# A change to a kernel

A Trainium2 kernel in Tile. Each change is traced through the code before it is run; then its result is given, and at the end why.

## The inputs

From the reference program:

~~~python
D_MODEL = 1024
BATCH = 1
SEQ = 1024
DEPTH = 1
DEC_BATCH = 1
DEC_SEQ = 32
PAST_LEN = 1024
CHUNK = 64
D_ATT = D_MODEL // 2
D_SSM = D_MODEL // 2
D_MIX = D_ATT + D_SSM
N_HEADS = D_ATT // 64
HEAD_DIM = 64
SSM_GROUP = 16
N_SSM_GROUPS = D_SSM // SSM_GROUP
STATE_DIM = 64
Q_BLOCK = 128
EPS = 1e-6
D_IN = 4 * D_ATT + 2 * D_SSM
kernel_name = 'hymba_s5_stickbreaking_stream_step'
~~~

The reference program's inputs, by name, type and shape:

~~~text
x_prompt: float32 [1, 1024, 1024]
x_sample: float32 [1, 32, 1024]
cache_k: float32 [1, 1, 1024, 8, 64]
cache_v: float32 [1, 1, 1024, 8, 64]
state_ssm_re: float32 [1, 1, 32, 64]
state_ssm_im: float32 [1, 1, 32, 64]
ln_g: float32 [1, 1024]
w_in: float32 [1, 1024, 3072]
ssm_a_re: float32 [1, 32, 64]
ssm_a_im: float32 [1, 32, 64]
ssm_log_dt: float32 [1, 32]
ssm_b_re: float32 [1, 32, 64, 16]
ssm_b_im: float32 [1, 32, 64, 16]
ssm_c_re: float32 [1, 32, 16, 64]
ssm_c_im: float32 [1, 32, 16, 64]
ssm_d: float32 [1, 512]
w_glu: float32 [1, 512, 512]
b_glu: float32 [1, 512]
g_att: float32 [1, 512]
g_ssm: float32 [1, 512]
w_out: float32 [1, 1024, 1024]
final_g: float32 [1024]
~~~

## The kernel

This version passes the check below. Parts that the changes do not touch are left out, as marked.

~~~python
import math
from contextlib import ExitStack
import concourse.bass as bass
import concourse.tile as tile
from concourse import mybir
from concourse._compat import with_exitstack
F32 = mybir.dt.float32
F32R = mybir.dt.float32r
BF = mybir.dt.bfloat16
I32 = mybir.dt.int32
AF = mybir.ActivationFunctionType
OP = mybir.AluOpType
D = 1024
TP = 1024
TS = 32
T = TP + TS
H = 8
KT = D // 128
EPS = 1e-6
TC = [(0, 256), (256, 384), (640, 416)]
NM = 416
NCH = 133
NB = 134
NK = 25
RSS = 47
RSW = 60
LEAD = 1
WARM = 9
SQP = ()
SQD = 0
WL = {1: ((1, slice(0, 1)),), 2: ((0, slice(1, 3)), (1, slice(1, 3))), 4: ((0, slice(3, 8)),), 5: ((1, slice(3, 8)),)}
PREP = [("w", 1, slice(0, 1)), ("x", 1), ("w", 0, slice(1, 3)), ("w", 1, slice(1, 3)), ("x", 2), ("p", 3), ("s", 0), ("x", 3), ("w", 0, slice(3, 5)), ("p", 3), ("x", 4), ("w", 1, slice(3, 5)), ("s", 1), ("p", 4), ("x", 5), ("w", 0, slice(5, 8)), ("s", 2), ("p", 5), ("x", 6), ("w", 1, slice(5, 8)), ("x", 7), ("l", 4), ("l", 5), ("p", 60), ("s", 3), ("s", 4), ("s", 5), ("s", 6), ("s", 7)]
PST = 44
TMB = 2
WDVE = 8
OY = 2000.0
OZ = 3000.0
PUT = 1
WAIT = {'md': (0, 0, 4, 2), 'Tm': (10, 14, 7, 8), 'ud': (1, 1, 2, 5), 'ul': (2, 1, 1, 1), 'yd': (1, 2, 2, 2), 'yj': (5, 0, 2, 3), 'W': (5, 2, 1, 1), 'U': (8, 6, 3, 10), 'b': (2, 1, 1, 1), 'S': (1, 1, 1, 1), 'V': (1, 1, 1, 1), 'glu': (11, 11, 10), 'T': (1, 1, 1, 1), 'y': (17, 10, 16, 14), 'gate': (10, 10, 10, 11)}
MAGIC = 12582912.0
TURN = 6.2831845
NEG = -1e30
CW = 1057
RATIO = (2.15, 1.2, 1.35, 1.05, 1.6, 0.7, 1.55, 0.95)
LAG = 2
GPW = (128, 256, 384, 512, 640, 896, 1024)
ST = 2
DY = 1800.0
WY = 500.0
WSTEP = {(1, 1): 0, (2, 1): 256, (2, 5): 512}
DEC = [(2, 1, 3), (3, 0, 1)]
EARLY = (0,)
ORDER = [f"{n}{m}" for n in "us" for m in range(4)] + [f"g{p}" for p in EARLY] + ["q0", "k0", "v0"]
# ... lines 54 to 59 left out
def hymba_step(ctx, tc, xT, xn, w_in, ln_g, kcT, vc, w_glu, b_glu, w_out, g_att, g_ssm, final_g,
# ... lines 61 to 63 left out
    const = ctx.enter_context(tc.tile_pool(name="const", bufs=1))
    big = ctx.enter_context(tc.tile_pool(name="big", bufs=1))
    wst = ctx.enter_context(tc.tile_pool(name="wst", bufs=2))
    dram = ctx.enter_context(tc.tile_pool(name="dram", bufs=1, space=bass.MemoryType.DRAM))
    psum = ctx.enter_context(tc.tile_pool(name="psum", bufs=1, space=bass.MemoryType.PSUM))
    ctx.enter_context(tc.manual_schedule())
    def pt(tag, n):
        return psum.tile([128, 512], F32, name=tag, tag=tag, bufs=n)
    def p_pj():
        return pt("pj", 2)
    def p_z():
        return pt("z", 2)
    def p_tr():
        return pt("tr", 2)
    def p_pv():
        return pt("pv", 2)
    def act(out, in_, f=AF.Copy, **kw):
        nc.scalar.activation(out, in_, f, **kw)
    def tt(out, a, b, op, eng=None):
        (eng or nc.vector).tensor_tensor(out, a, b, op)
    def ts(out, a, s1, s2, o1, o2=None, eng=None):
        if o2 is None:
            (eng or nc.vector).tensor_scalar(out, a, s1, None, o1)
        else:
            (eng or nc.vector).tensor_scalar(out, a, s1, s2, o1, o2)
    lng = const.tile([128, KT], F32, name="lng")
    xh = big.tile([128, KT, T], F32R, name="xh")
    xl = big.tile([128, KT, T], F32R, name="xl")
    raw_t, hi_t, lo_t = {}, {}, {}
    NWC = 24
    def w_load(ci):
        r = wst.tile([128, KT // 2, 128], F32, name="w_raw")
        nc.scalar.dma_start(r, w_in[ci // 2][:, KT // 2 * (ci % 2):KT // 2 * (ci % 2 + 1)])
        raw_t[ci] = r
    def w_split(ci, eng=None):
        if ci % 2 == 0:
            hi_t[ci // 2] = wst.tile([128, KT, 128], F32R, name="w_hi")
            lo_t[ci // 2] = wst.tile([128, KT, 128], F32R, name="w_lo")
        c = slice(KT // 2 * (ci % 2), KT // 2 * (ci % 2 + 1))
        h, l = hi_t[ci // 2][:, c], lo_t[ci // 2][:, c]
        act(h, raw_t[ci])
        tt(l, raw_t.pop(ci), h, OP.subtract, eng or nc.gpsimd)
    U0, GS0 = 0, 4
    V, QK, GA = [[ORDER.index(f"{a}{p}") for p in range(4)] for a in ("v", "q", "g")]
    ident = const.tile([128, 128], F32, name="ident")
    identb = const.tile([128, 128], BF, name="identb")
    maskb = const.tile([128, 160], BF, name="maskb")
    ones = const.tile([128, 1], F32, name="ones")
    nc.vector.memset(ones, 1.0)
    mhalf = const.tile([128, 1], F32, name="mhalf")
    nc.vector.memset(mhalf, -0.5)
    gatt = const.tile([128, 4], F32, name="gatt")
    gssm = const.tile([128, 4], F32, name="gssm")
    bglu = const.tile([128, 4], F32, name="bglu")
    rsA = const.tile([128, 9], F32, name="rsA")
    rsS = const.tile([128, 9], F32, name="rsS")
    Q = {}
    def open_pair0():
        p0 = ctx.enter_context(tc.tile_pool(name="p0", bufs=1))
        Q["A"] = p0.tile([128, TP], F32R, name="qA")
        Q["K"] = p0.tile([128, TP], F32R, name="kA")
        qB[0] = p0.tile([128, TP], F32R, name="qB0")
        kB[0] = p0.tile([128, TP], F32R, name="kB0")
        Q["KL"] = p0.tile([128, TP], F32R, name="kLA")
        kL[0] = p0.tile([128, TP], F32R, name="kL0")
        nc.gpsimd.memset(Q["KL"][64:128].bitcast(F32), 0.0)
        nc.gpsimd.memset(kL[0][0:64].bitcast(F32), 0.0)
        vS[0] = p0.tile([128, 8, 256], F32R, name="vS0")
        for nm in ("BDh", "BDl"):
            Q[nm] = p0.tile([128, 4, 128], F32R, name=nm)
            nc.gpsimd.memset(Q[nm].bitcast(F32), 0.0)
        Q["KSh"] = p0.tile([128, 4, TS], F32R, name="KSh")
        Q["KSl"] = p0.tile([128, 4, TS], F32R, name="KSl")
        Q["p"] = p0
    qB, kB, kL, vS = {}, {}, {}, {}
    kvst = ctx.enter_context(tc.tile_pool(name="kvst", bufs=2))
    ssm_d = dram.tile([128, 4, T], F32, name="ssm_d")
    att_d = dram.tile([128, 4, T], F32, name="att_d")
    gs_d = dram.tile([128, 4, T], F32, name="gs_d")
    tga_d = dram.tile([128, 4, T], F32, name="tga_d")
    yp_d = dram.tile([T, D], F32, name="yp_d")
    vs_d = dram.tile([TS, 4, 128], F32, name="vs_d")
    def rsqrt(out, src, inv_n, t1, t2):
        g = nc.gpsimd
        ts(t1, src, inv_n, EPS, OP.mult, OP.add, g)
        tt(out, t1, mhalf[:t1.shape[0]].to_broadcast(list(t1.shape)), OP.pow, g)
        tt(t2, out, out, OP.mult, g)
        tt(t2, t2, t1, OP.mult, g)
        ts(t2, t2, -0.5, 1.5, OP.mult, OP.add, g)
        tt(out, out, t2, OP.mult, g)
    def sums(rs, sq):
        pp = p_tr()
        s_, a_, b_ = rsc, rst[:, 0], rst[:, 1]
        nc.vector.memset(s_, 1.0)
        for b in range(9):
            n = min(128, T - 128 * b)
            nc.tensor.matmul(pp[:n, b:b + 1], sq[:, 128 * b:128 * b + n], ones,
                             start=True, stop=True)
        nc.vector.tensor_copy(s_[:, 0:8], pp[:, 0:8])
        nc.vector.tensor_copy(s_[0:TS, 8:9], pp[0:TS, 8:9])
        rsqrt(rs, s_, 1.0 / 512, a_, b_)
    s2 = ExitStack()
    ss = s2.enter_context(tc.tile_pool(name="ss", bufs=1))
    pin = ss.tile([128, 3, 16], F32, name="pin")
    mds = [dram.tile([256, 128], F32, name=f"md{i}") for i in range(2)]
    zz = ss.tile([128, 128], F32, name="zz", tag="WT")
    nc.vector.memset(zz, 0.0)
    xTr = xT.rearrange("(k p) t -> p k t", p=128)
    rsx = const.tile([128, T], F32, name="rsx")
    xin = tc.tile_pool(name="xin", bufs=1, side="right")
    xp = xin.__enter__()
    def x_split(k, c=slice(0, T)):
        act(xh[:, k, c], xr[k][:, c], scale=lng[:, k:k + 1])
        nc.vector.scalar_tensor_tensor(xl[:, k, c], xr[k][:, c], lng[:, k:k + 1], xh[:, k, c], OP.mult, OP.subtract)
    def x_sq(k):
        act(xr[k], xr[k], AF.Square)
        if 0 < k < 4:
            tt(xr[0], xr[0], xr[k], OP.add, nc.gpsimd)
        elif k > 4:
            tt(xr[4], xr[4], xr[k], OP.add)
        if k == 7:
            tt(xr[0], xr[0], xr[4], OP.add)
    rsc = const.tile([128, 9], F32, name="rsc")
    rst = const.tile([128, 2, 9], F32, name="rst")
    def x_rs():
# ... lines 189 to 197 left out
        for i, (t0, n) in enumerate(TC):
# ... lines 199 to 203 left out
            act(rsx[:, t0:t0 + n], pb[:, :n])
            done.add(f"rs{i}")
            yield 3 if i == 0 else 1
    def blk(b):
        return min(128, T - 128 * b), slice(128 * b, min(T, 128 * b + 128))
    w01 = [ss.tile([128, KT, 128], F32, name="w01", tag="U", bufs=2) for _ in range(2)]
    def w01_load(c, k, eng=None):
        (eng or nc.sync).dma_start(w01[c][:, k], w_in[c][:, k])
    def w01_split(c, k):
        act(hi_t[c][:, k], w01[c][:, k])
        tt(lo_t[c][:, k], w01[c][:, k], hi_t[c][:, k], OP.subtract)
    P = ss.tile([128, 24, 16], F32, name="P")
    PW = ss.tile([128, 2, 16, 9], F32, name="PW")
    n_p = [0]
    def pv():
        n_p[0] += 1
        return P[:, n_p[0] - 1]
    def stt(out, a, sc, b_, o1, o2):
        nc.vector.scalar_tensor_tensor(out, a, sc, b_, o1, o2)
    def exp_(out, x, t1, t2):
# ... lines 224 to 240 left out
        ki = ss.tile([128, 16], I32, name="ki")
# ... lines 242 to 246 left out
    are, aim, ldt = pin[:, 0], pin[:, 1], pin[:, 2]
    dt, mag, ang, fr, fi, w1, w2, w3, phi, den, x1, x2, sn, cs_, ar1 = [pv() for _ in range(15)]
    def params_a():
        nc.gpsimd.memset(PW[:, 0, :, 0:1], 1.0)
        nc.gpsimd.memset(PW[:, 1, :, 0:1], 0.0)
        yield from exp_(dt, ldt, w1, w2)
        tt(ang, aim, dt, OP.mult)
        yield
# ... lines 255 to 269 left out
        yield
        yield from exp_(mag, w3, w1, w2)
        for src in (mag, m8, m8):
            tt(m8, src, src, OP.mult)
# ... lines 274 to 285 left out
    def some(n):
        for _ in range(n):
            next(pa, None)
    xr = [xp.tile([128, T], F32, name=f"xr{k}") for k in range(KT)]
    for c in range(2):
        hi_t[c] = wst.tile([128, KT, 128], F32R, name="w_hi")
        lo_t[c] = wst.tile([128, KT, 128], F32R, name="w_lo")
# ... lines 293 to 308 left out
    cst = ss.tile([128, 160], F32, name="cst", tag="V", bufs=2)
# ... lines 310 to 321 left out
    for o in PREP:
# ... lines 323 to 330 left out
        else:
            w_load(o[1])
    tasks, done = [], set()
    now = [0]
    def spawn(g):
        tasks.append([0, g])
    def tick():
        now[0] += 1
        for t in list(tasks):
            w = t[0]
            if (w not in done) if isinstance(w, str) else (w > now[0]):
                continue
            try:
                w = next(t[1])
            except StopIteration:
                tasks.remove(t)
                continue
            t[0] = w if isinstance(w, str) else now[0] + w
    def p_c():
        n_b[0] += 1
        return p_pv() if n_b[0] % 3 == 2 else p_pj()
    def after(f, m):
        if m >= 0:
            yield f"{f}{m}"
    n_b = [0]
    later = []
    def run_later():
        for f in list(later):
            f[0] -= 1
            if f[0] <= 0:
                later.remove(f)
                f[1]()
# ... lines 363 to 406 left out
    def put(dst, src):
        later.append([PUT, lambda: nc.sync.dma_start(dst, src)])
    def scaled(i, t0, n, ps, st):
        o = st.tile([128, NM], F32, name="kv_out")
        tt(o[:, :n], ps[:, :n], rsx[:, t0:t0 + n], OP.mult)
        return o
    def flush():
        while later:
            run_later()
# ... lines 416 to 449 left out
    def split_v(p, st):
        def evac(i, t0, n, ps):
            vo = scaled(i, t0, n, ps, st)
            put(vT_out[p * 128:(p + 1) * 128, t0:t0 + n], vo[:, :n])
            def fin():
# ... lines 455 to 463 left out
                if m < n:
                    e = pp[0:TS, nb * 128:(nb + 1) * 128]
                    vn = st.tile([128, NM], F32, name="kv_out")
# ... lines 467 to 470 left out
    def silu(i, t0, n, ps, st, dst):
        zo = scaled(i, t0, n, ps, st)
        sg = st.tile([128, NM], F32, name="kv_out")
        act(sg[:, :n], zo[:, :n], AF.Sigmoid)
        tt(sg[:, :n], sg[:, :n], zo[:, :n], OP.mult)
        put(dst[:, t0:t0 + n], sg[:, :n])
    def ga_evac(p, st):
        def evac(i, t0, n, ps):
            silu(i, t0, n, ps, st, tga_d[:, p])
        return evac
    def stack_v(dst, src):
        for hh in range(2):
            act(dst[:, :, 192 * hh:192 * hh + 64], src[:, :, 64 * hh:64 * hh + 64])
        for hh in range(2):
            tt(dst[:, :, 64 + 64 * hh:128 + 64 * hh], src[:, :, 64 * hh:64 * hh + 64],
               dst[:, :, 192 * hh:192 * hh + 64], OP.subtract)
    def drain(g):
        for _ in g:
            pass
    with ExitStack() as s1:
        Y1 = {}
        def open_y1():
            nc.vector.tensor_copy(identb, ident)
            nc.vector.tensor_copy(maskb, cst)
            xin.__exit__(None, None, None)
            y1 = s1.enter_context(tc.tile_pool(name="y1", bufs=1, side="right"))
            Y1["y"] = y1.tile([128, 4, T], F32, name="y_nat")
            Y1["p"] = y1
            done.add("open")
        h0t = ss.tile([128, 2, 16], F32, name="h0t")
        nc.sync.dma_start(h0t, h0)
        bm = ss.tile([128, 2, 16, 16], F32, name="bm", tag="Y")
        nc.sync.dma_start(bm, bmat)
        dst = ss.tile([128, 32], F32, name="dst")
        nc.sync.dma_start(dst, dsk)
        kidx = ss.tile([128, NK], F32, name="kidx")
        nc.sync.dma_start(kidx, consts_in[:, 288:288 + NK])
        gp = nc.gpsimd
        hpi = ss.tile([128, 1], F32, name="hpi")
        nc.vector.memset(hpi, math.pi / 2)
        def sincos(s_out, c_out, u, t1):
            act(s_out, u, AF.Sin, scale=TURN)
            stt(t1, u, -1.0, u, OP.mult, OP.min)
            act(c_out, t1, AF.Sin, scale=TURN, bias=hpi)
        def cms(ore, oim, ar, ai, br, bi, t, eng=None, conj=False):
            for o, a, b, c, d, f in ((ore, ar, br, ai, bi, conj), (oim, ar, bi, ai, br, not conj)):
                tt(o, a, b, OP.mult, eng)
                yield
                tt(t, c, d, OP.mult, eng)
                yield
                tt(o, o, t, OP.add if f else OP.subtract, eng)
                yield
        def cm(*a):
            for _ in cms(*a):
                pass
        def cmw(out, a, s, b, t):
            n = out.shape[1] // 2
            tt(t, s, b[:, n:3 * n], OP.mult)
            yield
            tt(out, a, b[:, 0:2 * n], OP.mult)
            yield
            tt(out, out, t, OP.add)
            yield
        def cmr(out, a, b, t, conj=False):
            r = [a[:, i:i + 1].to_broadcast(list(b.shape)) for i in range(2)]
            tt(t, r[1], b[:, ::-1], OP.mult)
            yield
            tt(out, r[0], b, OP.mult)
            yield
            for i in range(2):
                tt(out[:, i], out[:, i], t[:, i], OP.add if conj == (i == 0) else OP.subtract)
                yield
        bb = ss.tile([128, 2, 16, 16], F32, name="bb")
        fin = ss.tile([128, 4, 16], F32, name="fin")
        def params_b():
            tt(x1, are, are, OP.mult)
            tt(x2, aim, aim, OP.mult)
            tt(den, x1, x2, OP.add)
            nc.vector.reciprocal(den, den)
            sincos(sn, cs_, phi, x1)
            tt(PW[:, 0, :, 1], mag, cs_, OP.mult)
            tt(PW[:, 1, :, 1], mag, sn, OP.mult)
        def params_c():
            t9 = ss.tile([128, 16, 8], F32, name="t9", tag="Ms")
            for s in (1, 2, 4):
                br = PW[:, 0, :, s:s + 1].to_broadcast([128, 16, s])
                bi = PW[:, 1, :, s:s + 1].to_broadcast([128, 16, s])
                cm(PW[:, 0, :, s + 1:2 * s + 1], PW[:, 1, :, s + 1:2 * s + 1],
                   PW[:, 0, :, 1:s + 1], PW[:, 1, :, 1:s + 1], br, bi, t9[:, :, :s])
        def params_d():
            yield "pb"
            ai1 = PW[:, 1, :, 1]
            ts(ar1, PW[:, 0, :, 1], -1.0, None, OP.add)
            tt(x1, ar1, are, OP.mult)
            tt(x2, ai1, aim, OP.mult)
            tt(sn, ai1, are, OP.mult)
            tt(cs_, ar1, aim, OP.mult)
            tt(x1, x1, x2, OP.add)
            tt(x2, sn, cs_, OP.subtract)
            tt(fr, x1, den, OP.mult)
            tt(fi, x2, den, OP.mult)
            tb = ss.tile([128, 16, 16], F32, name="tb", tag="tW")
            frb = fr[:, :, None].to_broadcast([128, 16, 16])
            fib = fi[:, :, None].to_broadcast([128, 16, 16])
            for _ in cms(bb[:, 0], bb[:, 1], bm[:, 0], bm[:, 1], frb, fib, tb):
                yield 1
            done.add("pd")
        M = {m: {} for m in range(4)}
        RT = ss.tile([128, 2, 16, NK], F32, name="RT")
        def angles():
            u = ss.tile([128, 16, NK], F32, name="ang_u", tag="E")
            v = ss.tile([128, 16, NK], F32, name="ang_v", tag="W")
            sb = [128, 16, NK]
            kb = kidx[:, None, :].to_broadcast(sb)
            yield "pa"
            tt(v, kb, p8[:, :, None].to_broadcast(sb), OP.mult)
            yield 1
            ts(v, v, MAGIC, MAGIC, OP.add, OP.subtract)
            yield 1
            tt(u, kb, ph[:, :, None].to_broadcast(sb), OP.mult)
            yield 1
            tt(u, u, v, OP.subtract)
            yield 1
            tt(v, kb, pl[:, :, None].to_broadcast(sb), OP.mult)
            yield 1
            tt(u, u, v, OP.add)
            yield 1
            ts(u, u, 0.5, -0.5, OP.min, OP.max)
            yield 1
            sincos(RT[:, 1], RT[:, 0], u, v)
            params_b()
            done.add("pb")
            yield 2
            params_c()
            done.add("pc")
        def s_tables(m):
            z = M[m]
            g = slice(4 * m, 4 * m + 4)
            yield from after("V", m - 1)
            yield from after("T", m - 1)
            cb = ss.tile([128, 2, 4, 32], F32, name="cb")
            nc.sync.dma_start(cb, cbd[:, :, g])
            cv = ss.tile([128, 3, 4, 16], F32, name="cv")
            nc.sync.dma_start(cv[:, 0:2], cvec[:, :, g])
            ts(cb[:, 1], cb[:, 1], -1.0, None, OP.mult, None, gp)
            ts(cv[:, 1], cv[:, 1], -1.0, None, OP.mult, None, gp)
            gp.tensor_copy(cv[:, 2], cv[:, 0])
            yield "pc"
            Pm = ss.tile([128, 5, 4, 9], F32, name="Pm")
            act(Pm[:, 0:2], PW[:, 0:1, g].to_broadcast([128, 2, 4, 9]))
            act(Pm[:, 2], PW[:, 1, g], scale=-1.0)
            act(Pm[:, 3], PW[:, 1, g])
            act(Pm[:, 4], PW[:, 1, g], scale=-1.0)
            sh = [128, 8, 8, 16]
            def two(t, i, c=None):
                a = t[:, i:i + 2].rearrange("p r q k -> p (r q) k")
                return (a if c is None else a[:, :, c][:, :, ::-1])[..., None].to_broadcast(sh)
            def three(t):
                return t.rearrange("p r q c -> p (r q) c")[:, :, None, :].to_broadcast([128, 12, 8, 16])
            yield "pd"
            Bm = ss.tile([128, 3, 4, 16], F32, name="Bm")
            act(Bm[:, 0:2], bb[:, :, g])
            act(Bm[:, 2], bb[:, 0, g])
            W = ss.tile([128, 2, 4, 8, 16], F32, name="W")
            t = ss.tile([128, 8, 8, 16], F32, name="tW")
            for _ in cmw(W.rearrange("p r q j c -> p (r q) j c"), two(Pm, 0, slice(0, 8)),
                         two(Pm, 2, slice(0, 8)), three(Bm), t):
                yield 1
            z.update(cb=cb, W=W)
            done.add(f"W{m}")
            FT = ss.tile([128, 3, 4, 8], F32, name="FT")
            act(FT[:, 0:2], RT[:, 0:1, g, 16:24].to_broadcast([128, 2, 4, 8]))
            act(FT[:, 2], RT[:, 1, g, 16:24], scale=-1.0)
            NR = ss.tile([128, 2, 4, 16], F32, name="NR")
            act(NR, RT[:, :, g, 0:16])
            if m == 0:
                yield "rs2"
            yield from after("S", m - 2)
            rot = z["rot"] = ss.tile([128, 2, 4, NB], F32, name="rot", bufs=2)
            ro = rot.rearrange("p r q n -> p (r q) n")[:, :, 0:128].rearrange("p q (a b) -> p q a b", b=16)
            s4 = [128, 4, 8, 16]
            for r, f in ((0, FT[:, 2]), (1, RT[:, 1, g, 16:24])):
                tt(t[:, 4 * r:4 * r + 4], f[..., None].to_broadcast(s4),
                   RT[:, 1 - r, g, None, 0:16].to_broadcast(s4), OP.mult)
                yield 1
            tt(ro, two(FT, 0), NR.rearrange("p r q k -> p (r q) k")[:, :, None, :].to_broadcast(sh), OP.mult)
            yield 1
            tt(ro, ro, t, OP.add)
            yield 1
            act(rot[:, :, :, 128], RT[:, :, g, 24])
            act(rot[:, :, :, 129:NB], RT[:, :, g, 0:5])
            dec = z["dec"] = ss.tile([128, 4, NB], F32, name="dec", bufs=2)
            act(dec, m8[:, g][:, :, None].to_broadcast([128, 4, NB]))
            gp.memset(dec[:, :, 0:1], 0.0)
            gp.memset(dec[:, :, 129:130], 0.0)
            done.add(f"rot{m}")
            yield from after("Y", m - 2)
            V = z["V"] = ss.tile([128, 2, 4, 8, 16], F32, name="V", bufs=2)
            for _ in cmw(V.rearrange("p r q j c -> p (r q) j c"), two(Pm, 0, slice(1, 9)),
                         two(Pm, 3, slice(1, 9)), three(cv), t):
                yield 1
            done.add(f"V{m}")
        def s_mats(m):
            z = M[m]
            yield f"W{m}"
            yield WAIT["W"][m]
            yield from after("B", m - 1)
            W, cb = z["W"], z["cb"]
            WT = ss.tile([128, 2, 4, 128], F32, name="WT")
            for r in range(2):
                pp = p_tr()
                for a in range(4):
                    nc.tensor.transpose(pp[:, a * 128:(a + 1) * 128],
                                        W[:, r, a].rearrange("p j c -> p (j c)"), ident)
                act(WT[:, r], pp.rearrange("p (a b) -> p a b", a=4))
                yield 1
            pm = p_tr()
            for a in range(4):
                o = pm[:, a * 32:(a + 1) * 32]
                nc.tensor.matmul(o, W[:, 0, a].rearrange("p j c -> p (j c)"), cb[:, 0, a],
                                 start=True, stop=False)
                nc.tensor.matmul(o, W[:, 1, a].rearrange("p j c -> p (j c)"), cb[:, 1, a],
                                 start=False, stop=True)
            Ms = ss.tile([128, 16, 8], F32, name="Ms")
            act(Ms, pm[:, :128].rearrange("p (g c) -> p c g", c=16))
            yield 1
            dd = ss.tile([128, 16, 8], F32, name="dd")
            rr = slice(96, 128)
            tt(dd[rr], ident[rr, 112:128][:, :, None].to_broadcast([32, 16, 8]),
               dst[rr, 8 * m:8 * m + 8][:, None, :].to_broadcast([32, 16, 8]), OP.mult)
            tt(Ms[rr], Ms[rr], dd[rr], OP.add)
            md = mds[m % 2]
            if WAIT["md"][m]:
                yield WAIT["md"][m]
            nc.sync.dma_start(md[0:128], Ms.rearrange("p c g -> p (c g)"))
            z["WT"] = WT
            done.add(f"T{m}")
            yield from after("Y", m - TMB)
            yield "open"
            Tm = Y1["p"].tile([128, 8, 128], F32, name="Tm", bufs=TMB)
            if WAIT["Tm"][m]:
                yield WAIT["Tm"][m]
            nc.sync.dma_start(Tm, bass.AP(tensor=md.tensor, offset=md.offset,
                                          ap=[[2048, 8], [128, 16], [2048, 8], [1, 128]]))
            z["Tm"] = Tm
            done.add(f"M{m}")
        def u_store(m, uj):
            if WAIT["ud"][m]:
                yield WAIT["ud"][m]
            UD[m] = dram.tile([8, 128, NCH], F32, name="ud", bufs=4)
            nc.sync.dma_start(UD[m].rearrange("j p n -> p j n"), uj)
            done.add(f"u{m}")
        def u_raw(m):
            uj = ss.tile([128, 8, NCH], F32, name="uj", bufs=2)
            def scale(i, t0, n):
                yield f"rs{i}"
                for o, r, c in parts(t0, n):
                    tt(uj[:, :, o], uj[:, :, o], jn(rsx[:, c]), OP.mult)
                if i == 2:
                    yield from u_store(m, uj)
            def evac(i, t0, n, ps):
                if i == 0:
                    nc.gpsimd.memset(uj[:, :, 128:129], 0.0)
                for o, r, c in parts(t0, n):
                    act(uj[:, :, o], jn(ps[:, r]))
                spawn(scale(i, t0, n))
            return evac
        def parts(t0, n):
            mm = min(n, TP - t0)
            return [(slice(c, c + (e - a) // 8), slice(a, e), slice(t0 + a, t0 + e))
                    for a, e, c in ((0, mm, t0 // 8), (mm, n, 129)) if e > a]
        def jn(a):
            return a.rearrange("p (n j) -> p j n", j=8)
        def u_evac(m):
            uj = None
            def evac(i, t0, n, ps):
                nonlocal uj
                if i == 0:
                    uj = ss.tile([128, 8, NCH], F32, name="uj", bufs=2)
                    nc.gpsimd.memset(uj[:, :, 128:129], 0.0)
                for o, r, c in parts(t0, n):
                    tt(uj[:, :, o], jn(ps[:, r]), jn(rsx[:, c]), OP.mult)
                if i == 2:
                    spawn(u_store(m, uj))
            return evac
        UD = {}
        def u_load(m):
            yield f"u{m}"
            yield from after("Y", m - 2)
            yield WAIT["ul"][m]
            U = ss.tile([128, 8, NCH], F32, name="U", bufs=2)
            nc.sync.dma_start(U, UD[m].rearrange("j (c g) n -> (j c) g n", g=8))
            M[m]["U"] = U
            done.add(f"U{m}")
        def s_states(m):
            z = M[m]
            yield f"U{m}"
            yield WAIT["U"][m]
            yield f"T{m}"
            yield WAIT["T"][m]
            yield from after("Y", m - 2)
            U, WT, rot, dec = z["U"], z["WT"], z["rot"], z["dec"]
            yield "open"
            b = Y1["p"].tile([128, 2, 4, NB], F32, name="bst", bufs=2)
            for a in range(4):
                pb = p_tr()
                for r in range(2):
                    for g2 in range(2):
                        nc.tensor.matmul(pb[g2 * 64:g2 * 64 + 64, r * NCH:(r + 1) * NCH],
                                         WT[:, r, a, g2 * 64:g2 * 64 + 64], U[:, 2 * a + g2],
                                         start=True, stop=True)
                act(b[:, :, a, 1:NB], pb[:, :2 * NCH].rearrange("p (r n) -> p r n", r=2))
                yield 1
            done.add(f"B{m}")
            yield from after("S", m - 1)
            E = ss.tile([128, 2, 4, NB], F32, name="E")
            t = ss.tile([128, 2, 4, NB], F32, name="st_t")
            n1 = slice(1, NB)
            gp.memset(E[:, :, :, 0:1], 0.0)
            yield f"rot{m}"
            yield WAIT["b"][m]
            for _ in cmr(E[..., n1], rot[..., n1], b[..., n1], t[..., n1], True):
                yield 1
            nc.vector.tensor_copy(E[:, :, :, 129], h0t[:, :, 4 * m:4 * m + 4])
            for r in range(2):
                nc.vector.tensor_tensor_scan(E[:, r].rearrange("p a n -> p (a n)"),
                                             dec.rearrange("p a n -> p (a n)"),
                                             E[:, r].rearrange("p a n -> p (a n)"), 0.0,
                                             OP.mult, OP.add)
                yield 1
            for _ in cmr(b, rot, E, t):
                yield 1
            f4 = fin.rearrange("p (s r) g -> p s r g", r=2)
            for i_, n in ((0, 128), (1, 133)):
                act(f4[:, i_, :, 4 * m:4 * m + 4], b[:, :, :, n])
            z["S"] = b
            done.add(f"S{m}")
        def s_out(m):
            z = M[m]
            yield f"S{m}"
            yield f"V{m}"
            yield f"M{m}"
            yield WAIT["S"][m]
            U, Tm, V, S = z["U"], z["Tm"], z["V"], z["S"]
            Tg = Tm.rearrange("p i (c g) -> p (i c) g", g=8)
            Y = ss.tile([128, 8, NCH], F32, name="Y")
            Yv = Y.rearrange("p (a h) n -> p h a n", h=2)
            for a0 in (0, 2):
                py = [p_z(), p_z()]
                for a in (a0, a0 + 1):
                    o = [py[g2][:, (a - a0) * NCH:(a - a0 + 1) * NCH] for g2 in range(2)]
                    for g2 in range(2):
                        nc.tensor.matmul(o[g2], Tg[:, :, 2 * a + g2], U[:, 2 * a + g2], start=True, stop=False)
                    if a == 0:
                        yield WAIT["V"][m]
                    for g2 in range(2):
                        r = slice(64 * g2, 64 * g2 + 64)
                        for ri in range(2):
                            nc.tensor.matmul(o[g2], V[r, ri, a].rearrange("p i c -> p (i c)"),
                                             S[r, ri, a, 0:NCH], start=False, stop=(ri == 1))
                for g2 in range(2):
                    act(Yv[:, g2, a0:a0 + 2], py[g2][:, :2 * NCH].rearrange("p (g n) -> p g n", g=2),
                        AF.Gelu_apprx_tanh)
                yield 1
            yd = dram.tile([128, 8, NCH], F32, name="yd", bufs=2)
            if WAIT["yd"][m]:
                yield WAIT["yd"][m]
            nc.sync.dma_start(yd, Y)
            if WAIT["yj"][m]:
                yield WAIT["yj"][m]
            yj = ss.tile([128, 8, NCH], F32, name="yj", tag="uj", bufs=2)
            nc.sync.dma_start(yj, yd.rearrange("(i c) g n -> (c g) i n", c=16))
            done.add(f"Y{m}")
            yield WAIT["y"][m]
            act(Y1["y"][:, m, 0:TP].rearrange("p (n i) -> p i n", i=8), yj[:, ::-1, 0:128])
            act(Y1["y"][:, m, TP:T].rearrange("p (n i) -> p i n", i=8), yj[:, ::-1, 129:133])
            done.add(f"y{m}")
        def gs_evac(m):
            def evac(i, t0, n, ps):
                put(gs_d[:, m, t0:t0 + n], scaled(i, t0, n, ps, kvst)[:, :n])
            return evac
        ev = {}
        def at_step(slot, k, f, *a):
            ev.setdefault((slot, k), []).append((f, a))
        def slot(i, g):
            for k, _ in enumerate(g):
                tick()
                for f, a in ev.pop((i + k // 24, k % 24), []):
                    f(*a)
            assert not [e for e in ev if e[0] == i], ev
        at_step(RSS // 24, RSS % 24, spawn, x_rs())
        at_step(PST // 24, PST % 24, spawn, angles())
        at_step(PST // 24, PST % 24, spawn, params_d())
        done.add("pa")
        at_step(2, 14, open_y1)
        at_step(0, 23, spawn, s_tables(0))
        for m in range(4):
            at_step(m + 1, 0, spawn, u_load(m))
            at_step(m + 1, 0, spawn, s_mats(m))
            at_step(m + 1, 1, spawn, s_states(m))
            if m < 3:
                at_step(m + 2, 0, spawn, s_tables(m + 1))
            at_step(m + 2, 0, spawn, s_out(m))
        def open_glu():
            yield "y3"
            nc.sync.dma_start(st_out, fin)
            s2.close()
            open_pair0()
            gl = s1.enter_context(tc.tile_pool(name="gl", bufs=1, side="right"))
            G["p"] = gl
            Y1["sq"] = gl.tile([128, T], F32, name="sqS")
            G["h"] = gl.tile([128, 4, 512], F32R, name="wgh")
            G["l"] = gl.tile([128, 4, 512], F32R, name="wgl")
            ra = gl.tile([128, 3, 512], F32, name="wgra", tag="yh")
            rb = gl.tile([128, 1, 512], F32, name="wgrb", tag="yl")
            nc.sync.dma_start(ra, w_glu[:, 0:3])
            nc.sync.dma_start(rb, w_glu[:, 3:4])
            yield 10
            for k in range(4):
                r = ra[:, k] if k < 3 else rb[:, 0]
                act(G["h"][:, k], r)
                tt(G["l"][:, k], r, G["h"][:, k], OP.subtract)
                yield 1
            done.add("G")
        def lag(m):
            f = u_evac(m)
            def g(i, *a):
                yield f"rs{i}"
                yield f"u{m - 2}"
                f(i, *a)
            return lambda *a: spawn(g(*a))
        G = {}
        YH = {}
        def glu_y(i):
            t0, n = TC[i]
            gl = G["p"]
            yh = gl.tile([128, 4, NM], F32R, name="yh")
            yl = gl.tile([128, 4, NM], F32R, name="yl")
            act(yh[:, :, :n], Y1["y"][:, :, t0:t0 + n])
            tt(yl[:, :, :n], Y1["y"][:, :, t0:t0 + n], yh[:, :, :n], OP.subtract)
            YH[i] = yh, yl
        def glu(i):
            yield "G" if i == 0 else f"glu{i - 1}"
            glu_y(i)
            yield WAIT["glu"][i]
            t0, n = TC[i]
            yh, yl = YH[i]
            for m in range(4):
                ps = p_z()
                for k in range(4):
                    for f, (a, b) in enumerate(((G["h"], yh), (G["h"], yl), (G["l"], yh))):
                        nc.tensor.matmul(ps[:, :n], a[:, k, m * 128:(m + 1) * 128], b[:, k, :n],
                                         start=(k == 0 and f == 0), stop=(k == 3 and f == 2))
                sg = G["p"].tile([128, NM], F32, name="sg", bufs=2)
                act(sg[:, :n], ps[:, :n], AF.Sigmoid, bias=bglu[:, m:m + 1])
                yv = Y1["y"][:, m, t0:t0 + n]
                tt(yv, yv, sg[:, :n], OP.mult)
                sq = Y1["sq"][:, t0:t0 + n]
                if m == 0:
                    act(sq, yv, AF.Square)
                else:
                    act(sg[:, :n], yv, AF.Square)
                    tt(sq, sq, sg[:, :n], OP.add, nc.gpsimd)
                yield 2
            done.add(f"glu{i}")
        tg = {}
        def gate_load(m):
            tg[m] = G["p"].tile([128, T], F32, name="gs", tag=("yl", "yh")[m % 2])
            nc.sync.dma_start(tg[m], gs_d[:, m])
        def ssm_gate():
            yield "glu2"
            gate_load(0)
            gate_load(1)
            yield 3
            for m in range(4):
                yv = Y1["y"][:, m]
                nc.vector.scalar_tensor_tensor(yv, yv, gssm[:, m:m + 1], tg[m], OP.mult, OP.mult)
                sg = Y1["p"].tile([128, T], F32, name="sgs", tag="bst", bufs=2)
                act(sg, tg[m], AF.Sigmoid)
                tt(yv, yv, sg, OP.mult, gp)
                put(ssm_d[:, m], yv)
                if m < 2:
                    gate_load(m + 2)
                yield WAIT["gate"][m]
            sums(rsS, Y1["sq"])
        at_step(6, 0, spawn, open_glu())
        for i in range(3):
            at_step(6, 0, spawn, glu(i))
        at_step(6, 0, spawn, ssm_gate())
        def until(f):
            while f not in done:
                assert tasks
                tick()
        b0 = iter((p_z, p_z, p_pv, p_pj, p_pj, p_pv))
        slot(0, proj_first([u_raw(0), u_raw(1)], [lambda: next(b0)()] * 2))
        b2 = iter((p_z, p_z, p_pv))
        slot(2, proj(U0 + 2, lag(2), lambda: next(b2)()))
        slot(3, proj(U0 + 3, lag(3), p_c))
        for m in range(4):
            slot(4 + m, proj(GS0 + m, gs_evac(m), p_c))
        for n, p in enumerate(EARLY):
            slot(8 + n, proj(GA[p], ga_evac(p, kvst), p_c))
        until("G")
        n = 8 + len(EARLY)
        slot(n, proj(QK[0], split_q(0, kvst)))
        slot(n + 1, proj(QK[0] + 1, split_k(0, kvst)))
        slot(n + 2, proj(V[0], split_v(0, kvst)))
        while tasks:
            tick()
        flush()
    p1 = ctx.enter_context(tc.tile_pool(name="p1", bufs=1))
    Q["sqA"] = p1.tile([128, T], F32, name="sqA")
    s3 = ctx.enter_context(ExitStack())
    at = s3.enter_context(tc.tile_pool(name="at", bufs=1))
    qB[1] = at.tile([128, TP], F32R, name="qB1")
    kB[1] = at.tile([128, TP], F32R, name="kB1")
    kL[1] = at.tile([128, TP], F32R, name="kL1")
    nc.gpsimd.memset(kL[1][0:64].bitcast(F32), 0.0)
    vS[1] = at.tile([128, 8, 256], F32R, name="vS1")
    NC_ = 2
    cbuf = [at.tile([128, CW], F32, name=f"cb{i}") for i in range(NC_)]
    for c in cbuf:
        nc.vector.memset(c[:, CW - 1:CW], 1.0)
    n_c = [0]
    attT = {}
    flags = set()
    ratio = [1.0]
    attS = at.tile([128, 4, TS], F32, name="attS")
    SC = 1.0 / 8.0
    def z_tile(mms, width, dst, mask):
        ps = p_z()
        for i, (a, b, nn) in enumerate(mms):
            nc.tensor.matmul(ps[:, :nn], a, b, start=(i == 0), stop=(i == len(mms) - 1 and mask is None))
        if mask is not None:
            nc.tensor.matmul(ps[:, width - mask.shape[1]:width], identb, mask, start=False, stop=True)
        act(dst[0], ps[:, :width], AF.Sigmoid, scale=-SC)
        act(dst[1], ps[:, :width], AF.Sigmoid, scale=SC)
    def beta(n):
        if n <= 512:
            return at.tile([128, 512], F32, name="betaS", bufs=2)
        return at.tile([128, CW - 1], F32, name="betaL", bufs=4)
    def c_tile():
        n_c[0] += 1
        return cbuf[n_c[0] % NC_]
    def s1_unit(p, h, j, out):
        q = Q["A"] if h == 0 else qB[p % 2]
        k = Q["K"] if h == 0 else kB[p % 2]
        kl = Q["KL"] if h == 0 else kL[p % 2]
        nm = 256 * (j + 1)
        fin = None
        for t in (2 * j, 2 * j + 1):
            n = 128 * (t + 1)
            c, be = c_tile(), beta(n if t % 2 else n + 128)
            out.append(be)
            o = CW - 1 - n
            qs = slice(128 * t, 128 * t + 128)
            for s0 in range(0, nm, 512):
                e = min(s0 + 512, max(n, s0 + 256))
                w = min(e, n) - s0
                mms = [(q[:, qs], k[:, s0:e], e - s0), (q[:, qs], kl[:, s0:e], e - s0)]
                z_tile(mms, w, (c[:, o + s0:o + s0 + w], be[:, s0:s0 + w]),
                       maskb[:, 0:128] if s0 + w == n else None)
                if fin is not None:
                    s1_fin(*fin)
                    fin = None
                yield 2 * (e - s0 + 6) / 2.4 + 55
            fin = c, be, n
        s1_fin(*fin)
    def s1_fin(c, be, n):
        o = CW - 1 - n
        cc = c[:, o:CW - 1]
        nc.vector.tensor_tensor_scan(cc[:, ::-1], cc[:, ::-1], cc[:, ::-1], 1.0, OP.mult, OP.bypass)
        tt(be[:, :n], be[:, :n], c[:, o + 1:CW], OP.mult, nc.gpsimd if n in GPW else None)
    st_q = []
    def run_st(n=1):
        for f in st_q:
            f[0] -= n
        while st_q and st_q[0][0] <= 0:
            st_q.pop(0)[1]()
    pvq = []
    n_g = [0, 0]
    n_w = [0]
    def pop_pv():
        _, c, f = pvq.pop(0)
        f()
        return c
    def push_pv(ids, cost, f):
        pvq.append((min(ids), cost, f))
        c = 0.0
        while len(pvq) > LAG:
            c += pop_pv()
        return c
    def w_tiles():
        n_w[0] += 1
        while any(i <= n_w[0] - 3 for i, _, _ in pvq):
            pop_pv()
        return (at.tile([128, 512], F32R, name="wth", bufs=3), at.tile([128, 512], F32R, name="wtl", bufs=3))
    def wt_split(pp, c0, n, nk=128):
        wh, wl = w_tiles()
        if c0:
            for w in (wh, wl):
                nc.gpsimd.memset(w[:, 0:c0].bitcast(F32), 0.0)
        act(wh[:nk, c0:n], pp[:nk, c0:n])
        tt(wl[:nk, c0:n], pp[:nk, c0:n], wh[:nk, c0:n], OP.subtract)
        return wh, wl
    def s3_unit(p, h, j, ba, bb_):
# ... lines 1077 to 1079 left out
        if h == 1:
# ... lines 1081 to 1083 left out
            tg = at.tile([128, 256], F32, name="tg", bufs=2)
            nc.sync.dma_start(tg, tga_d[:, p, 256 * j:256 * j + 256])
        def pv_mm(blocks, wh, wl):
            def f():
                if st["n"] == 0:
                    st["ps"] = p_pv()
                for kb, c0 in blocks:
                    for w in (wh, wl):
                        nc.tensor.matmul(st["ps"][:, 0:256], vs[:, kb, 128 * h:128 * h + 128], w[:, c0:c0 + 256],
                                         start=(st["n"] == 0), stop=(st["n"] == 2 * nblk - 1))
                        st["n"] += 1
                if st["n"] == 2 * nblk:
                    end()
            return f
        def end():
            if h == 0:
                attT[p, j] = at.tile([128, 256], F32, name="attT", bufs=4)
# ... lines 1101 to 1130 left out
    def chain(*gs):
        for g in gs:
            r = yield from g
        return r
    kraw = {}
    def k_load(qd, i):
        p = 2 * qd + i % 2
        kraw[i] = at.tile([128, 512], F32, name="kc_raw", bufs=2)
        nc.sync.dma_start(kraw[i], kcT[p * 128:(p + 1) * 128, 512 * (i // 2):512 * (i // 2) + 512])
    def v_load(qd, i):
        kraw[i] = at.tile([128, 2, 256], F32, name="kc_raw", bufs=2)
        if i == 4:
            nc.sync.dma_start(kraw[i][0:TS, 0], vs_d[:, 2 * qd:2 * qd + 2].rearrange("k p c -> k (p c)"))
            return
        nc.sync.dma_start(kraw[i], vc[256 * i:256 * i + 256, 256 * qd:256 * qd + 256]
                          .rearrange("(b k) c -> k b c", k=128))
# ... lines 1147 to 1150 left out
        def split(i):
            sp[i] = w_tiles()
            kr = kraw.pop(i)
            act(sp[i][0], kr)
            tt(sp[i][1], kr, sp[i][0], OP.subtract)
            if i < 2:
                k_load(qd, i + 2)
            else:
                v_load(qd, i - 2)
# ... lines 1160 to 1183 left out
    def decode_s3(qd, be):
        st = {"n": 0}
        def mm(blocks, wh, wl, vh, vl, nk, last=False):
            def f():
# ... lines 1188 to 1195 left out
                if last:
                    R = kvst.tile([128, NM], F32, name="kv_out")
# ... lines 1198 to 1202 left out
        def end():
            pp = p_tr()
            nc.tensor.transpose(pp[0:64, 0:128], st["R"][:, 0:64], ident)
            pr = pp[0:64, 0:128].rearrange("p (a h q) -> p h a q", h=2, q=32)
            for h in range(2):
                act(attS[64 * h:64 * h + 64, 2 * qd:2 * qd + 2], pr[:, h])
            for p in (2 * qd, 2 * qd + 1):
                a = attS[:, p]
                add_sq(p, slice(TP, T), a)
                nc.vector.scalar_tensor_tensor(a, a, gatt[:, p:p + 1], tgs[:, p % 2], OP.mult, OP.mult)
                nc.sync.dma_start(att_d[:, p, TP:T], a)
            flags.add(f"dec{qd}")
        tgs = at.tile([128, 2, TS], F32, name="tgs")
# ... lines 1216 to 1244 left out
    def pipeline():
# ... lines 1246 to 1253 left out
        def tail(u, out):
            if u[0] == "dec":
                yield from decode_s3(u[1], out[0])
            else:
                yield from s3_unit(*u, *out)
        for i, u in enumerate(units + [None, None]):
            out = []
# ... lines 1261 to 1303 left out
    def add_sq(p, c, a):
        s = Q["sqA"]
        if p == 0:
            act(s[:, c], a, AF.Square)
        else:
            t = kvst.tile([128, NM], F32, name="kv_out")
            n = c.stop - c.start
            act(t[:, :n], a, AF.Square)
            tt(s[:, c], s[:, c], t[:, :n], OP.add, nc.gpsimd)
    def flag(f):
        flags.add(f)
        yield 0.0
    def need(f):
        flush()
        yield f
# ... lines 1319 to 1348 left out
    def wout_load(k):
        if k % 4 in (1, 2):
            wr[k] = wst.tile([128, D], F32, name="wraw2", tag=("w_hi", "w_lo")[k % 4 - 1])
            nc.sync.dma_start(wr[k], w_out[:, k])
            return
        for c in range(2):
            wr[k, c] = wst.tile([128, 512], F32, name="w_raw")
            nc.sync.dma_start(wr[k, c], w_out[:, k, 512 * c:512 * c + 512])
    def wout_split(k):
        full = wr.pop(k, None)
        for c in range(2):
            cs = slice(512 * c, 512 * c + 512)
            r = full[:, cs] if full is not None else wr.pop((k, c))
            act(xh[:, k, cs], r)
            tt(xl[:, k, cs], r, xh[:, k, cs], OP.subtract, nc.gpsimd if c else None)
            yield WY
    HALF = (slice(0, 512), slice(512, 1024))
    LAST = (slice(0, 512), slice(512, 768), slice(768, 1024))
    B = {}
    def open_out():
        p0 = Q["p"]
        B["O"] = p0.tile([128, 2, 4, 128], F32, name="O", tag="kL0")
        B["x"] = [p0.tile([128, D], F32, name=f"x{i}", tag=t) for i, t in enumerate(("qB0", "kB0"))]
    def open_x():
        x = Q["p"].tile([128, 2, D], F32, name="x23", tag="vS0")
        B["x"] += [x[:, 0], x[:, 1]]
    def o_load(d, b, B=B, i=None):
        n, tsl = blk(b)
        i = b if i is None else i
        nc.sync.dma_start(B["O"][:, i % 2, :, :n], d[:, :, tsl])
    def x_load_(d, b, B=B, i=None):
        n, tsl = blk(b)
        i = b if i is None else i
        nc.sync.dma_start(B["x"][i % 4][:n], d[tsl])
    def out_split(b, B=B, i=None):
        n, _ = blk(b)
        i = b if i is None else i
        o, S = B["O"][:, i % 2, :, :n], B["S"][i % 2]
        h, l = (S[:, 0], S[:, 1]) if n == 128 else (S[:, 0, :, 0:n], S[:, 0, :, n:2 * n])
        act(h, o)
        tt(l, o, h, OP.subtract)
    def out_half(br, rs, b, bank, B=B, i=None):
# ... lines 1391 to 1393 left out
        for cs in HALF if n == 128 else LAST:
# ... lines 1395 to 1410 left out
            if br and n < 128:
                t = wst.tile([128, 512], F32, name="w_raw")
                act(t[:n, :m], ps[n:2 * n, :m])
                nc.vector.scalar_tensor_tensor(o, t[:n, :m], r, o, OP.mult, OP.add)
    def piece(t, c0):
        n = t.shape[2]
        cs = slice(c0, c0 + n)
        for k, e in ((0, None), (2, nc.gpsimd)):
            act(xh[:, 4 + k:6 + k, cs], t[:, k:k + 2])
            tt(xl[:, 4 + k:6 + k, cs], t[:, k:k + 2], xh[:, 4 + k:6 + k, cs], OP.subtract, e)
    def piece_load(c0, n, tag):
        t = wst.tile([128, 4, n], F32, name="wraw4", tag=tag)
        nc.sync.dma_start(t, w_out[:, 4:8, c0:c0 + n])
        wr[c0] = t, c0
    def wout_pre():
        for c0, n, tag in ((0, 256, "w_hi"), (256, 256, "w_lo"), (512, 128, "w_raw"), (640, 128, "w_raw")):
            piece_load(c0, n, tag)
        yield 0.0
    def wout_step(i, k):
        if i:
            out_early()
        if (i, k) in WSTEP:
            piece(*wr.pop(WSTEP[i, k]))
    def out_early():
        if "S1_2" in flags and "O" not in B:
            open_out()
            for i in range(2):
                o_load(ssm_d, order[i], B, i)
                x_load_(xn, order[i], B, i)
    def wout_ssm():
        out_early()
        yield OY
        piece_load(768, 256, "w_hi")
        B["S"] = [wst.tile([128, 2, 4, 128], F32R, name=f"S{i}", tag=t) for i, t in ((0, "w_hi"), (1, "w_lo"))]
        out_split(order[0], B, 0)
        yield OZ
    order = (6, 7, 0, 1, 4, 5, 2, 3, 8)
    def ssm_half():
        for i, b in enumerate(order):
# ... lines 1450 to 1455 left out
            for k, c in enumerate(out_half(1, rsS, b, p_pj, B, i)):
# ... lines 1457 to 1461 left out
                if k == 3:
# ... lines 1463 to 1468 left out
                    if i < 4:
                        yield from wout_split(i)
                    if i < 3:
                        wout_load(i + 1)
        ssm_store(8)
    def ssm_store(i):
        n, tsl = blk(order[i])
        nc.sync.dma_start(yp_d[tsl], B["x"][i % 4][:n])
    def gate(p, **kw):
        return [] if p in EARLY else [proj(GA[p], ga_evac(p, kvst), **kw)]
    def qk(p, **kw):
        return [need(f"A{p - 1}"), proj(QK[p], split_q(p, kvst)), proj(QK[p] + 1, split_k(p, kvst), **kw),
                flag(f"qkv{p}")]
# ... lines 1482 to 1495 left out
    with ExitStack() as s4:
        ou = s4.enter_context(tc.tile_pool(name="ou", bufs=1))
        gf = ou.tile([128, D], F32, name="gf")
        C = {"O": Q["p"].tile([128, 2, 4, 128], F32, name="O", tag="qA"),
             "S": [Q["p"].tile([128, 2, 4, 128], F32R, name="S0", tag="kA"),
                   ou.tile([128, 2, 4, 128], F32R, name="S1")],
             "x": [ou.tile([128, D], F32, name=f"x{i}") for i in range(4)]}
        def loads(i):
            o_load(att_d, order[i], C, i)
            x_load_(yp_d, order[i], C, i)
        def norm_sum(i):
            b = order[i]
            n, tsl = blk(b)
            pp = p_tr()
            nc.tensor.matmul(pp[:n, 0:1], Q["sqA"][:, tsl], ones, start=True, stop=True)
            nc.vector.tensor_copy(rsc[:n, b:b + 1], pp[:n, 0:1])
            rsqrt(rsA[:n, b:b + 1], rsc[:n, b:b + 1], 1.0 / 512, rst[:n, 0, b:b + 1], rst[:n, 1, b:b + 1])
        R = {}
        def norm(i, c):
            n, _ = blk(order[i])
            pieces = HALF if n == 128 else LAST
            if c == 0:
                R[i] = ou.tile([128, 4], F32, name="s2_", bufs=2)
# ... lines 1519 to 1521 left out
            sq = ou.tile([128, 512], F32, name="sqy", bufs=2)
# ... lines 1523 to 1536 left out
        def scale(i, cs=slice(0, D)):
            n, _ = blk(order[i])
            y = C["x"][i % 4][:n, cs]
            nc.vector.scalar_tensor_tensor(y, y, R[i][:n, 1:2], gf[:n, cs], OP.mult, OP.mult)
        def store(i, cs=slice(0, D)):
            n, tsl = blk(order[i])
            nc.sync.dma_start(y_out[tsl, cs], C["x"][i % 4][:n, cs])
        n_o = [0]
        def bank():
            n_o[0] += 1
            return p_z() if n_o[0] % 2 else p_pj()
# ... lines 1548 to 1594 left out
def _layout(i):
    import numpy as np
    f = np.float32
    A = {k: np.asarray(v) for k, v in i.items()}
# ... lines 1599 to 1637 left out
_OUTS = [("y_out", (T, D)), ("kT_out", (512, T)), ("vT_out", (512, T)), ("st_out", (128, 4, 16))]
def kernel(**inputs):
    import numpy as np
    import concourse.bacc as bacc
    from concourse.bass_utils import run_bass_kernel_spmd
    nc = bacc.Bacc("TRN2", target_bir_lowering=False, num_devices=1)
    arrays, args = {}, []
    for name, a in _layout(inputs).items():
        a = np.ascontiguousarray(a)
        arrays[f"in_{name}"] = a
        args.append(nc.dram_tensor(f"in_{name}", a.shape, mybir.dt.from_np(a.dtype), kind="ExternalInput").ap())
    for name, shape in _OUTS:
        args.append(nc.dram_tensor(name, shape, F32, kind="ExternalOutput").ap())
# ... lines 1651 to 1661 left out
~~~

## The check

Each version is built for the chip and then run in the instruction-level simulator with its race detector on. The run must end, and the outputs must be finite and agree with the reference within bounds. A version can fail by a data race, a semaphore race, a deadlock, NaN or inf, wrong values, a read of memory that it has not written, or a refusal by the build. The simulator fills memory that was never written with NaN and refuses most reads of bytes that still belong to an earlier tile. Tile gives a tile its slot at its first write; tiles of one tag take their slots in the order in which the code first writes them, while other ready work may be reordered; a deadlock over slots is found when the kernel is built. The race detector takes semaphore waits and drains, with what follows from them, as order. Queue order serves between TensorE's matmuls and transposes, except in the row-tile case below; on another engine it does not order a compute instruction's write after an earlier compute instruction's read, whatever the distance. It also counts as data races, when nothing orders them, two engines on one PSUM bank and 32-partition quadrant, reads included; two matmuls from different row tiles of one tiling mode into one bank and quadrant; and two Pool instructions in which different Q7 cores both read or both write the same 16 partitions, the cores being counted from each operand's start partition. A wait on an engine's compute instruction covers its earlier compute instructions. Most reads of SBUF or PSUM bytes last written under another tensor's name are refused, padding included.

## Change 1, to the kernel above

~~~diff
--- before.py
+++ after.py
@@ -717,8 +717,10 @@
         def u_store(m, uj):
             if WAIT["ud"][m]:
                 yield WAIT["ud"][m]
-            UD[m] = dram.tile([8, 128, NCH], F32, name="ud", bufs=4)
-            nc.sync.dma_start(UD[m].rearrange("j p n -> p j n"), uj)
+            yield from after("Y", m - 2)
+            U = ss.tile([128, 8, NCH], F32, name="U", bufs=2)
+            nc.sync.dma_start(U.rearrange("(j c) g n -> j c g n", c=16), uj.rearrange("(c g) j n -> j c g n", g=8))
+            M[m]["U"] = U
             done.add(f"u{m}")
         def u_raw(m):
             uj = ss.tile([128, 8, NCH], F32, name="uj", bufs=2)
@@ -753,18 +755,9 @@
                 if i == 2:
                     spawn(u_store(m, uj))
             return evac
-        UD = {}
-        def u_load(m):
-            yield f"u{m}"
-            yield from after("Y", m - 2)
-            yield WAIT["ul"][m]
-            U = ss.tile([128, 8, NCH], F32, name="U", bufs=2)
-            nc.sync.dma_start(U, UD[m].rearrange("j (c g) n -> (j c) g n", g=8))
-            M[m]["U"] = U
-            done.add(f"U{m}")
         def s_states(m):
             z = M[m]
-            yield f"U{m}"
+            yield f"u{m}"
             yield WAIT["U"][m]
             yield f"T{m}"
             yield WAIT["T"][m]
@@ -832,14 +825,10 @@
                     act(Yv[:, g2, a0:a0 + 2], py[g2][:, :2 * NCH].rearrange("p (g n) -> p g n", g=2),
                         AF.Gelu_apprx_tanh)
                 yield 1
-            yd = dram.tile([128, 8, NCH], F32, name="yd", bufs=2)
             if WAIT["yd"][m]:
                 yield WAIT["yd"][m]
-            nc.sync.dma_start(yd, Y)
-            if WAIT["yj"][m]:
-                yield WAIT["yj"][m]
-            yj = ss.tile([128, 8, NCH], F32, name="yj", tag="uj", bufs=2)
-            nc.sync.dma_start(yj, yd.rearrange("(i c) g n -> (c g) i n", c=16))
+            yj = ss.tile([128, 8, NCH], F32, name="yj")
+            nc.sync.dma_start(yj.rearrange("(c g) i n -> i c g n", g=8), Y.rearrange("(i c) g n -> i c g n", c=16))
             done.add(f"Y{m}")
             yield WAIT["y"][m]
             act(Y1["y"][:, m, 0:TP].rearrange("p (n i) -> p i n", i=8), yj[:, ::-1, 0:128])
@@ -865,7 +854,6 @@
         at_step(2, 14, open_y1)
         at_step(0, 23, spawn, s_tables(0))
         for m in range(4):
-            at_step(m + 1, 0, spawn, u_load(m))
             at_step(m + 1, 0, spawn, s_mats(m))
             at_step(m + 1, 1, spawn, s_states(m))
             if m < 3:
~~~

### Trace

1. The hunks, in order.
 - `u_store`: the DRAM tile `ud` is dropped. It now waits for `Y{m-2}`, allocates `U` (tag `U`, bufs 2) and issues one SBUF to SBUF DMA on `nc.sync`. The destination view is `U.rearrange("(j c) g n -> j c g n", c=16)` and the source view is `uj.rearrange("(c g) j n -> j c g n", g=8)`.
 - `UD = {}` and `u_load` are removed, with the flag `U{m}` and the delay `WAIT["ul"]`.
 - `s_states` waits on `u{m}` in place of `U{m}`.
 - `s_out`: the DRAM tile `yd` and the delay `WAIT["yj"]` are removed. `yj` moves from tag `uj` to its own tag `yj` with the pool's bufs=1. One SBUF to SBUF DMA goes from `Y` to `yj`, with both partition axes split.
 - The spawn of `u_load(m)` is removed.
 No PSUM bank and no manual semaphore is touched.

2. Is the index map of the first DMA the same permutation? Before, `UD[m]` held [j, p, n] = uj[p, j, n], and `U` took "j (c g) n -> (j c) g n", so U[16j+c, g, n] = uj[8c+g, j, n]. Now the destination element (j, c, g, n) is U[16j+c, g, n] and the source element is uj[8c+g, j, n].
 - First: j=0, c=0, g=0 takes uj partition 0 to U partition 0.
 - Middle: j=3, c=5, g=2 takes uj partition 42, plane 3, to U partition 53, plane 2.
 - Last: j=7, c=15, g=7 takes uj partition 127 to U partition 127.
 Shapes are [8,16,8,133] on both sides. As tensor algebra the map is unchanged.

3. The second DMA. Before, yd[(i c), g, n] = Y and yj[(c g), i, n] came from it. Now `yj.rearrange("(c g) i n -> i c g n", g=8)` names yj[8c+g, i, n] and `Y.rearrange("(i c) g n -> i c g n", c=16)` names Y[16i+c, g, n]. The map is the same, and the shapes are [8,16,8,133] on both sides. Intent is preserved here too.

4. Written bytes. `uj` columns 0..127 and 129..132 come from the evacuations through `parts` (for i=2, t0=640 and n=416: mm=384 gives columns 80..127, and the rest gives 129..132). Column 128 comes from `nc.gpsimd.memset(uj[:, :, 128:129], 0.0)`. All 133 columns are therefore written before `u_store` at i==2. `Y` is filled by the `Yv[:, g2, a0:a0 + 2]` activations for a0=0 and 2. No source byte is unwritten.

5. Flags. Does anything still wait on `U{m}`? The only printed waiter was `s_states`, now on `u{m}`. `M[m]["U"] = U` precedes `done.add(f"u{m}")`, so `z["U"]` exists when it is read. `lag(m)` waits on `u{m-2}`: m=2 on `u0`, m=3 on `u1`, and both come from `u_raw`. For m=0 and 1 `after("Y", m - 2)` yields nothing. For m=2 `u_store` waits for `Y0`, and `Y0` depends on `u0`, `S0`, `V0` and `M0`, none of which needs `u2`. For m=3 it is `Y1`, likewise. There is no cycle in the flags.

6. Slots. `U` tiles 0 and 1 take the two slots. Tile 2 is written after flag `Y0`, when the matmuls reading U0 in `s_out(0)` have been issued. Tag `uj` now holds only uj 0..3 in two slots: uj2 comes after `u0`'s DMA is issued and uj3 after `u1`'s. Tag `yj` has one slot, and yj(m+1) must follow the two `act(Y1["y"]...` reads of yj(m), which come `WAIT["y"][m]` = 17, 10, 16 ticks after `Y{m}`. Successive `s_out` spawns are 24 steps apart, but their real starts depend on the flags. An inversion is not shown by the printed lines.

7. Space. `yj` adds 8*133*4 = 4256 bytes per partition to pool `ss`. The pool total cannot be formed, since `exp_` and other parts are left out. This stays open as a smaller risk.

8. Engine legality: are these SBUF views allowed in a DMA? Row length of `uj` and `U` is 8*133 = 1064 elements. As [step, count], writing R for one partition row:
 - U view: [16R, 8], [R, 16], [133, 8], [1, 133].
 - uj view: [133, 8], [8R, 16], [R, 8], [1, 133].
 The leading dim of the uj view is a step of 133 elements inside a partition, and its two later dims step whole partitions. The U view steps partitions in dim 1 as well. The Trainium skill's DMA page states that the DGE takes the partition from dim 0 only and applies later steps inside that partition's row, so such an SBUF pattern lands in unrelated bytes. It adds that the compiler rejects the plain transposed form and that blocking should use separate DMAs or the DRAM side. The exempt case, a destination walked through a shape register, is not used here.

9. Does merging dims remove the problem? On the U side g and n merge to 1064 contiguous elements. On the uj side c and g merge (8R = 8*R) to [R, 128], but j stays outside. The two sides merge different pairs: U joins g with n, uj joins c with g. One common iteration shape must keep all of j, c, g and n, so four dims remain: 8 x 16 x 8 x 133. The partition axis then spans two dims on each side, and on the uj side neither leads. Merging does not close the suspicion.

10. Did the old lines have this form? `UD[m].rearrange("j p n -> p j n")` against `uj` kept `p` leading on the SBUF side. `U` was used whole, and its DRAM view merges j and c (16 * 8 * 133 = 128 * 133), leaving three dims. `yd.rearrange("(i c) g n -> (c g) i n", c=16)` permuted DRAM only, against `yj` taken whole. The removed DRAM trip was what let every SBUF operand keep its partitions in dim 0. The yj side now repeats the fault: its view is [133, 8], [8R, 16], [R, 8], [1, 133].

11. Ordering of the new DMAs: each one's reads and writes are plain tile accesses, for which Tile generates the waits. There is no PSUM and no Pool access among them. No race is found.

12. Weighing. The data flow, flags and written bytes hold. The certain fault is the form of the four SBUF operands: partition steps in non-leading dims, a free dim leading on the uj and yj sides, and a four-dim common shape. It is met at the first `u_store`, on every schedule. It should be met at build, as an operand the DMA rules do not allow. If the builder lets it through, misplaced data (wrong values, or a refused read) would follow. A simulator that indexes flatly would let the version pass, which is the main alternative. The forecast is a refusal by the build.

Verdict before the run: the build refuses it (chance of passing: 22 in 100).

### Result

The version was refused by the build.

~~~text
ValueError: I-643: neuron-cc cannot compile the DMA traced at kernel.py:722. Its source access pattern on uj_280 is [[133, 8], [1064, 128], [1, 133]] ([step, count] in elements, after Bass reshaped it to match the other side), starting at element 0. Dim 0 has a step of 133, but dim 0 on SB visits partitions, which are 1064 elements apart in this tensor. To stay inside one partition, make that partition dim 0 with a count of 1 and put the steps in later dims, for example tile[p : p + 1, :].rearrange("o (a b) -> o a b", b=...). To visit several partitions, step a multiple of 1064 elements, or issue one DMA for each step of dim 0.
  line 1641, in kernel: r = run_bass_kernel_spmd(nc, [arrays], core_ids=[0]).results[0]
~~~

## Trying a fix

Step 8 found it, and step 10 its twin. The message's source on `uj_280` leads with [133, 8], the plane axis `j`, while partitions lie 1064 apart, c and g merged into [1064, 128]. A repair needs partition-only leading dims on both sides, also for `Y` and `yj`.

~~~diff
--- before.py
+++ after.py
@@ -720,5 +720,7 @@
             yield from after("Y", m - 2)
             U = ss.tile([128, 8, NCH], F32, name="U", bufs=2)
-            nc.sync.dma_start(U.rearrange("(j c) g n -> j c g n", c=16), uj.rearrange("(c g) j n -> j c g n", g=8))
+            for j in range(8):
+                for g in range(8):
+                    nc.sync.dma_start(U[16 * j:16 * j + 16, g], uj[g::8, j])
             M[m]["U"] = U
             done.add(f"u{m}")
@@ -829,5 +831,7 @@
                 yield WAIT["yd"][m]
             yj = ss.tile([128, 8, NCH], F32, name="yj")
-            nc.sync.dma_start(yj.rearrange("(c g) i n -> i c g n", g=8), Y.rearrange("(i c) g n -> i c g n", c=16))
+            for i in range(8):
+                for g in range(8):
+                    nc.sync.dma_start(yj[g::8, i], Y[16 * i:16 * i + 16, g])
             done.add(f"Y{m}")
             yield WAIT["y"][m]
~~~

Each DMA now pairs 16 partitions with 16 and 133 contiguous elements: steps of 1064 or 8512 in dim 0, nothing else crossing partitions. The 64 pairs keep the permutation. The refusal arose at line 1641, so slots and space were likely settled already. The new risks are 512 DMAs in all, with their waits, and partition slices of step 8, whose interleaved writes to `yj` must be tracked exactly. A pass is more likely than not. Chance of passing: 73 in 100.

The patched version passed the check.

The run confirms that both copies, split by plane and by `g`, pass the check together; neither hunk was run alone, so the one in `s_out` is not proven necessary, and the patched version was not run on a chip. The patch cures the fault for the check and keeps the direct SBUF to SBUF path. It gives up the single DMA per copy, each becoming 64 DMAs of 16 partitions.

## Why change 1 failed

The deciding rule comes from the message: dim 0 of an SBUF operand visits partitions, so its step must be a whole number of partition rows. The Trainium skill's DMA page agrees that the partition comes from dim 0 only. Before the change, the permutations were made on the DRAM side, so every SBUF operand kept its partitions first.

On a chip. The build refuses this version, so no program exists and nothing reaches a chip.

The trace in hindsight. Step 8 decided it, and step 10 rightly found the same form on `yj`. Step 9 rightly keeps the suspicion open but is false in "four dims remain: 8 x 16 x 8 x 133", and in "spans two dims on each side", since the partitions of `uj` sit in one dim. The message shows three dims, 8 x 128 x 133: a row of `U` is 8 * 133 elements, so `c` and `g` merge flat on that side as well. Step 12 repeats "a four-dim common shape" and blames "the four SBUF operands"; the message names only `uj`. The patched version keeps the new `yj` tag and the flags, so the doubts of steps 6 and 7 about its slot and the 4256 bytes are settled there. Step 7 left the pool total open because of left-out lines.

To carry over. For a DMA with an SBUF side, such as a direct SBUF to SBUF copy that replaces a trip through DRAM, write out [step, count] for each SBUF side after merging. Check that dim 0 steps whole partition rows and that the later dims stay inside one partition's row, apart from the exempt destination that step 8 names. Here a free dim, step 133 against a row of 1064, led the source.
